# Mamba-2 mixer: the decay matrix and the skip term are divided anew among ScalarE, VectorE and GpSimd, and the token convolution and C·B steps are rescheduled

A Trainium2 kernel in raw Bass, reviewed for correctness before it was run.

## The reference

~~~python
import math
import jax
import jax.numpy as jnp
from jax import lax
import numpy as np
D_MODEL = 2048
BATCH = 1
SEQ = 256
DEPTH = 2
N_A = DEPTH // 2
N_B = DEPTH - N_A
EXPAND = 2
D_INNER = EXPAND * D_MODEL
SSM_HEAD_DIM = 64
N_SSM_HEADS = D_INNER // SSM_HEAD_DIM
D_STATE = 128
N_GROUPS = 8
HEADS_PER_GROUP = N_SSM_HEADS // N_GROUPS
CONV_W = 4
CONV_DIM = D_INNER + 2 * N_GROUPS * D_STATE
IN_DIM = D_INNER + CONV_DIM + N_SSM_HEADS
CHUNK = 128
DIFF_HEAD_DIM = 64
N_DIFF_HEADS = D_MODEL // (2 * DIFF_HEAD_DIM)
Q_BLOCK = 128
NUM_BUCKETS = 32
MAX_DISTANCE = 128
D_FF = 4 * D_MODEL
NORM_EPS = 1e-6
kernel_name = "yoco_mamba2_diffattn_block"
def rms_norm(x, w, eps=NORM_EPS):
    xf = x.astype(jnp.float32)
    y = xf * lax.rsqrt(jnp.mean(xf * xf, axis=-1, keepdims=True) + eps)
    return (y * w.astype(jnp.float32)).astype(x.dtype)
def sq_relu_mlp(u, w1, w2):
    return jnp.square(jax.nn.relu(u @ w1)) @ w2
def causal_depthwise_conv(x, w, b):
    out = lax.conv_general_dilated(
        x, w[:, None, :], window_strides=(1,), padding=[(CONV_W - 1, 0)],
        dimension_numbers=("NWC", "WIO", "NWC"), feature_group_count=x.shape[-1])
    return out + b
def ssd_chunked_scan(xs, dt, A, Bm, Cm):
    bsz, L = xs.shape[0], xs.shape[1]
    nc = L // CHUNK
    def to_chunks(t):
        return jnp.moveaxis(t.reshape((bsz, nc, CHUNK) + t.shape[2:]), 1, 0)
    causal = jnp.tril(jnp.ones((CHUNK, CHUNK), dtype=bool))[None, :, :, None, None]
    def step(state, inp):
        x, d, b, c = inp
        a = d * A
        cum = jnp.cumsum(a, axis=1)
        seg = cum[:, :, None] - cum[:, None, :]
        decay = jnp.where(causal, jnp.exp(jnp.where(causal, seg, 0.0)), 0.0)
        cb = jnp.einsum("bign,bjgn->bijg", c, b)
        y_intra = jnp.einsum("bijg,bijgr,bjgr,bjgrp->bigrp", cb, decay, d, x)
        y_inter = jnp.einsum("bign,bgrpn,bigr->bigrp", c, state, jnp.exp(cum))
        to_end = jnp.exp(cum[:, -1:] - cum) * d
        new_state = (state * jnp.exp(cum[:, -1])[..., None, None]
                     + jnp.einsum("bjgn,bjgr,bjgrp->bgrpn", b, to_end, x))
        return new_state, y_intra + y_inter
    state0 = jnp.zeros((bsz, N_GROUPS, HEADS_PER_GROUP, SSM_HEAD_DIM, D_STATE), jnp.float32)
    _, ys = lax.scan(step, state0, (to_chunks(xs), to_chunks(dt), to_chunks(Bm), to_chunks(Cm)))
    return jnp.moveaxis(ys, 0, 1).reshape(xs.shape)
def mamba2_mixer(u, in_proj, conv_w, conv_b, dt_bias, A_log, D_skip, gate_norm_w, out_proj):
    bsz, L, _ = u.shape
    zxbcdt = u @ in_proj
    z = zxbcdt[..., :D_INNER]
    xbc = zxbcdt[..., D_INNER:D_INNER + CONV_DIM]
    dt_raw = zxbcdt[..., D_INNER + CONV_DIM:]
    xbc = jax.nn.silu(causal_depthwise_conv(xbc, conv_w, conv_b))
    xs = xbc[..., :D_INNER].astype(jnp.float32).reshape(bsz, L, N_GROUPS, HEADS_PER_GROUP, SSM_HEAD_DIM)
    Bm = xbc[..., D_INNER:D_INNER + N_GROUPS * D_STATE].astype(jnp.float32).reshape(bsz, L, N_GROUPS, D_STATE)
    Cm = xbc[..., D_INNER + N_GROUPS * D_STATE:].astype(jnp.float32).reshape(bsz, L, N_GROUPS, D_STATE)
    dt = jax.nn.softplus(dt_raw.astype(jnp.float32) + dt_bias.astype(jnp.float32))
    dt = dt.reshape(bsz, L, N_GROUPS, HEADS_PER_GROUP)
    A = -jnp.exp(A_log.astype(jnp.float32)).reshape(N_GROUPS, HEADS_PER_GROUP)
    y = ssd_chunked_scan(xs, dt, A, Bm, Cm)
    y = y + D_skip.astype(jnp.float32).reshape(N_GROUPS, HEADS_PER_GROUP)[:, :, None] * xs
    y = y.reshape(bsz, L, D_INNER)
    g = y * jax.nn.silu(z.astype(jnp.float32))
    g = g.reshape(bsz, L, N_GROUPS, D_INNER // N_GROUPS)
    g = g * lax.rsqrt(jnp.mean(g * g, axis=-1, keepdims=True) + 1e-5)
    g = g.reshape(bsz, L, D_INNER) * gate_norm_w.astype(jnp.float32)
    return g.astype(u.dtype) @ out_proj
def t5_causal_bucket(dist):
    n = jnp.maximum(dist, 0)
    max_exact = NUM_BUCKETS // 2
    nf = jnp.maximum(n, 1).astype(jnp.float32)
    large = max_exact + (jnp.log(nf / max_exact) / math.log(MAX_DISTANCE / max_exact)
                         * (NUM_BUCKETS - max_exact)).astype(jnp.int32)
    large = jnp.minimum(large, NUM_BUCKETS - 1)
    return jnp.where(n < max_exact, n, large)
def diff_attention(u, k, v, w_q, lq1, lk1, lq2, lk2, subln_w, out_proj, rel_bias, lambda_init):
    bsz, S, _ = u.shape
    q = (u @ w_q).reshape(bsz, S, N_DIFF_HEADS, 2, DIFF_HEAD_DIM)
    lam = (jnp.exp(jnp.sum(lq1.astype(jnp.float32) * lk1.astype(jnp.float32)))
           - jnp.exp(jnp.sum(lq2.astype(jnp.float32) * lk2.astype(jnp.float32)))
           + lambda_init)
    scale = DIFF_HEAD_DIM ** -0.5
    kpos = jnp.arange(S, dtype=jnp.int32)
    def block(i):
        start = i * Q_BLOCK
        qb = lax.dynamic_slice_in_dim(q, start, Q_BLOCK, axis=1)
        logits = jnp.einsum("bqhcd,bkhcd->bhcqk", qb, k).astype(jnp.float32) * scale
        qpos = start + jnp.arange(Q_BLOCK, dtype=jnp.int32)
        dist = qpos[:, None] - kpos[None, :]
        bias = jnp.transpose(rel_bias[t5_causal_bucket(dist)], (2, 0, 1))
        logits = logits + bias.astype(jnp.float32)[None, :, None]
        logits = jnp.where((dist >= 0)[None, None, None], logits, -jnp.inf)
        p = jax.nn.softmax(logits, axis=-1)
        attn = p[:, :, 0] - lam * p[:, :, 1]
        return jnp.einsum("bhqk,bkhe->bqhe", attn.astype(v.dtype), v)
    o = lax.map(block, jnp.arange(S // Q_BLOCK))
    o = jnp.moveaxis(o, 0, 1).reshape(bsz, S, N_DIFF_HEADS, 2 * DIFF_HEAD_DIM)
    o = rms_norm(o, subln_w, eps=1e-5) * (1.0 - lambda_init)
    return o.reshape(bsz, S, D_MODEL) @ out_proj
def setup_inputs(seed: int = 0) -> dict:
    key = jax.random.key(seed)
    ks = jax.random.split(key, 32)
    f32 = jnp.float32
    def nrm(k, shape, fan_in):
        return jax.random.normal(k, shape, f32) * (fan_in ** -0.5)
    def gain(k, shape):
        return 1.0 + 0.05 * jax.random.normal(k, shape, f32)
    x = jax.random.normal(ks[0], (BATCH, SEQ, D_MODEL), f32)
    a_in_proj = nrm(ks[1], (N_A, D_MODEL, IN_DIM), D_MODEL)
    a_conv_w = nrm(ks[2], (N_A, CONV_W, CONV_DIM), CONV_W)
    a_conv_b = 0.01 * jax.random.normal(ks[3], (N_A, CONV_DIM), f32)
    dt0 = jnp.exp(jax.random.uniform(ks[4], (N_A, N_SSM_HEADS), f32, math.log(1e-3), math.log(1e-1)))
    a_dt_bias = dt0 + jnp.log(-jnp.expm1(-dt0))
    a_A_log = jnp.log(jax.random.uniform(ks[5], (N_A, N_SSM_HEADS), f32, 1.0, 16.0))
    a_D = gain(ks[6], (N_A, N_SSM_HEADS))
    a_gate_norm_w = gain(ks[7], (N_A, D_INNER))
    a_out_proj = nrm(ks[8], (N_A, D_INNER, D_MODEL), D_INNER)
    kv_norm_w = gain(ks[9], (D_MODEL,))
    w_k = nrm(ks[10], (D_MODEL, N_DIFF_HEADS * 2 * DIFF_HEAD_DIM), D_MODEL)
    w_v = nrm(ks[11], (D_MODEL, N_DIFF_HEADS * 2 * DIFF_HEAD_DIM), D_MODEL)
    rel_bias = 0.5 * jax.random.normal(ks[12], (NUM_BUCKETS, N_DIFF_HEADS), f32)
    b_w_q = nrm(ks[13], (N_B, D_MODEL, N_DIFF_HEADS * 2 * DIFF_HEAD_DIM), D_MODEL)
    b_lambda_q1 = 0.1 * jax.random.normal(ks[14], (N_B, DIFF_HEAD_DIM), f32)
    b_lambda_k1 = 0.1 * jax.random.normal(ks[15], (N_B, DIFF_HEAD_DIM), f32)
    b_lambda_q2 = 0.1 * jax.random.normal(ks[16], (N_B, DIFF_HEAD_DIM), f32)
    b_lambda_k2 = 0.1 * jax.random.normal(ks[17], (N_B, DIFF_HEAD_DIM), f32)
    b_subln_w = gain(ks[18], (N_B, 2 * DIFF_HEAD_DIM))
    b_out_proj = nrm(ks[19], (N_B, D_MODEL, D_MODEL), D_MODEL)
    norm_pre_mix = gain(ks[20], (DEPTH, D_MODEL))
    norm_post_mix = gain(ks[21], (DEPTH, D_MODEL))
    norm_pre_mlp = gain(ks[22], (DEPTH, D_MODEL))
    norm_post_mlp = gain(ks[23], (DEPTH, D_MODEL))
    mlp_w1 = nrm(ks[24], (DEPTH, D_MODEL, D_FF), D_MODEL)
    mlp_w2 = nrm(ks[25], (DEPTH, D_FF, D_MODEL), D_FF)
    return {
        "x": x,
        "a_in_proj": a_in_proj, "a_conv_w": a_conv_w, "a_conv_b": a_conv_b,
        "a_dt_bias": a_dt_bias, "a_A_log": a_A_log, "a_D": a_D,
        "a_gate_norm_w": a_gate_norm_w, "a_out_proj": a_out_proj,
        "kv_norm_w": kv_norm_w, "w_k": w_k, "w_v": w_v, "rel_bias": rel_bias,
        "b_w_q": b_w_q, "b_lambda_q1": b_lambda_q1, "b_lambda_k1": b_lambda_k1,
        "b_lambda_q2": b_lambda_q2, "b_lambda_k2": b_lambda_k2,
        "b_subln_w": b_subln_w, "b_out_proj": b_out_proj,
        "norm_pre_mix": norm_pre_mix, "norm_post_mix": norm_post_mix,
        "norm_pre_mlp": norm_pre_mlp, "norm_post_mlp": norm_post_mlp,
        "mlp_w1": mlp_w1, "mlp_w2": mlp_w2,
    }
def reference(x, a_in_proj, a_conv_w, a_conv_b, a_dt_bias, a_A_log, a_D, a_gate_norm_w, a_out_proj,
              kv_norm_w, w_k, w_v, rel_bias,
              b_w_q, b_lambda_q1, b_lambda_k1, b_lambda_q2, b_lambda_k2, b_subln_w, b_out_proj,
              norm_pre_mix, norm_post_mix, norm_pre_mlp, norm_post_mlp, mlp_w1, mlp_w2):
    bsz, S, _ = x.shape
    h = x
    k_shared = None
    v_shared = None
    for l in range(DEPTH):
        u = rms_norm(h, norm_pre_mix[l])
        if l < N_A:
            mix = mamba2_mixer(u, a_in_proj[l], a_conv_w[l], a_conv_b[l], a_dt_bias[l], a_A_log[l],
                               a_D[l], a_gate_norm_w[l], a_out_proj[l])
        else:
            if l == N_A:
                kv_in = rms_norm(h, kv_norm_w)
                k_shared = (kv_in @ w_k).reshape(bsz, S, N_DIFF_HEADS, 2, DIFF_HEAD_DIM)
                v_shared = (kv_in @ w_v).reshape(bsz, S, N_DIFF_HEADS, 2 * DIFF_HEAD_DIM)
            j = l - N_A
            lambda_init = 0.8 - 0.6 * math.exp(-0.3 * l)
            mix = diff_attention(u, k_shared, v_shared, b_w_q[j], b_lambda_q1[j], b_lambda_k1[j],
                                 b_lambda_q2[j], b_lambda_k2[j], b_subln_w[j], b_out_proj[j],
                                 rel_bias, lambda_init)
        h = h + rms_norm(mix, norm_post_mix[l])
        m = sq_relu_mlp(rms_norm(h, norm_pre_mlp[l]), mlp_w1[l], mlp_w2[l])
        h = h + rms_norm(m, norm_post_mlp[l])
    return h
_drawn_inputs = setup_inputs
def setup_inputs(seed=0):
    import zlib
    import numpy as np
    out = dict(_drawn_inputs(seed))
    spreads = {}
    factors = {'a_conv_b': 4.878, 'b_lambda_q1': 200.0, 'b_lambda_q2': 4.089}
    for name, (base, spread) in spreads.items():
        noise = np.random.default_rng([zlib.crc32(name.encode()), seed]).standard_normal(out[name].shape)
        drawn = base * np.exp(spread * noise) if base else spread * noise
        out[name] = jnp.asarray(drawn.astype(out[name].dtype))
    for name, factor in factors.items():
        out[name] = (out[name] * factor).astype(out[name].dtype)
    return out
~~~

## The kernel before

This version passed the check below.

Parts that the change does not touch are left out, as marked.

~~~python
from contextlib import ExitStack
import numpy as np
import concourse.bass as bass
from concourse import mybir
F32 = mybir.dt.float32
F32R = mybir.dt.float32r
I32 = mybir.dt.int32
BF16 = mybir.dt.bfloat16
ALU = mybir.AluOpType
ACT = mybir.ActivationFunctionType
AX = mybir.AxisListType.X
P = 128
D = 2048
S = 256
MT = S // P
DI = 2 * D
G = 8
R = 8
PD = 64
NS = 128
NH = G * R
TAPS = 4
# ... lines 23 to 26 left out
HEADS = 16
HG = 4
QG = HEADS // HG
DH = 64
FF = 4 * D
BLK = 512
KT = D // P
NT = D // BLK
PIECES = 4
BUCKETS = 32
MAX_DISTANCE = 128
LAMBDA_INIT = 0.8 - 0.6 * float(np.exp(-0.3))
MASKED = -1.0e30
LEAD = 4
SLAB = 1024
SMALL_LOADS = 9
RING = 4
UNIT = 512
X_PHASE, KV_PHASE, B_PHASE = 32, 32, (0, 0)
SLOT = SLAB + UNIT // 4
SHIFT = {"v": KV_PHASE // 4}
LOGIT_BANKS = ((2, 7), (3, 4))
MLP_TURNS = ((4, 7), (5, 5), (6, 6), (7, 7), (4, 4), (5, 5), (6, 6), (7, 7))
TURN_BANKS = (((3, 3), (4, 4), (5, 5), (6, 6), (2, 2), (7, 7), (3, 3), (4, 4)), MLP_TURNS,
              ((5, 7), (6, 6), (2, 2), (7, 7), (5, 5), (6, 6), (2, 2), (7, 7)), MLP_TURNS)
SPREAD_BANK = (None, 6, 2, 6)
AWAKE_BANK = 2
END_TURNED = ((1, 1024, 1536), (2, 1536, 1792))
END_PARTS = ((0, 0, 0, 512), (0, 1, 0, 512), (0, 2, 0, 512), (0, 3, 0, 512),
             (1, 0, 0, 512), (1, 1, 0, 512), (1, 2, 0, 512), (1, 3, 0, 256), (1, 3, 256, 512))
END_PART_BANKS = (0, 1, 2, 3, 4, 5, 6, 7, 0)
END_AWAKE = 14
X_PIECES = ((0, 256), (256, 512), (512, 1024), (1024, 1536), (1536, 2048))
X_PIECE = (0, 1, 2, 2, 3, 3, 4, 4)
H_PIECES = ((0, 128), (128, 256), (256, 512), (512, 1024), (1024, 1536), (1536, 2048))
H_PIECE = ((0, 1), (2, 2), (3, 3), (3, 3), (4, 4), (4, 4), (5, 5), (5, 5))
LAST_PARTS = ((0, 0, 512), (1, 0, 256), (1, 256, 512))
AWAKE, FIRST_AWAKE = 24, (10, 13, 4)
H_STEPS = MT * len(H_PIECES)
Y_SUMS = MT * NT + 1
SEED_BITS, SEED_SLOPE, SEED_PLUS = 0x5F1FFFF9, 0.703952253, 2.38924456
CUBIC = 0.375 ** 0.5
# ... lines 69 to 80 left out
USUAL_PLAN = Plan((-7, -7, 0, 0), (0, 1, 0, 1), (-7, -4, 0, 2), (-5, -2, 4, 6), (3, 5, 7, 9), (5, 7, 9, 11), (7, 9, 11, 13),
                  5, 6, (7, 2, 7, 2))
LAST_PLAN = Plan((-7, -7, 0, 2), (0, 1, 0, 0), (-7, -4, 0, 2), (-5, -2, 4, 6), (3, 5, 7, 9), (5, 7, 9, 11), (7, 9, 11, 13),
# ... lines 84 to 115 left out
class Tally:
    def __init__(self, engine, sem):
        self.engine, self.sem, self.base, self.k, self.at = engine, sem, 0, 0, 0
    def mark(self, ins):
        ins.then_inc(self.sem, 1)
        self.k += 1
    def wait(self, back=0):
        self.engine.wait_ge(self.sem, self.at + self.k - back)
    def enter(self, t, per):
        self.base, self.k = self.base + self.k, 0
        self.at = self.base + t * per
    def leave(self, trips, per):
        assert self.k == per, f"{self.k} marks in the loop body, not {per}"
        self.base, self.k = self.base + per * trips, 0
        self.at = self.base
def column_bcast(ap, n):
    return ap.unsqueeze(2).to_broadcast([ap.shape[0], ap.shape[1], n])
def piece(n):
    return slice(n * D // PIECES, (n + 1) * D // PIECES)
def build(nc, w, out):
# ... lines 136 to 139 left out
    END_K = 248
    FIRST_HELD = mlp1.first + 244
    END_SPLITS = {0: (244, 245), 1: (246,), 2: (247,), 3: (248,), 4: (249, 250), 5: (251,), 6: (252, 253), 7: (254, 255)}
# ... lines 143 to 146 left out
    MIX_FIRST = units(("xs", 5)) + units(("dt", 1)) + units(("xs", 8))[5:] + units(("bc", 4), ("z", 8))
    DT_SLAB = MIX_FIRST.index(("dt", 0))
    FIRST_TURNS = {0: (0, 1), 3: (4, 5), 4: (6, 7)}
    MIX_BODY = units(("xs", 8), ("bc", 4), ("acc", 8), ("z", 8))
    MIX_LAST = units(("xs", 8), ("bc", 4), ("z", 8), ("acc", 8))
    ACC = units(("acc", 8))
    MLP_FIRST = [(u, i) for i in range(3) for u in ("up", "next")] + units(("up", 8))[3:] + units(("next", 8))[3:]
    MLP_BODY = units(("acc0", 8), ("up0", 8), ("acc1", 8), ("up1", 8))
    MLP_LAST = units(("acc0", 8), ("acc1", 8))
    UP_BLOCK = {"up": 0, "next": 1, "up0": 2, "up1": 3}
    RS_SPREAD, RS_USED = ("next", 3), ("next", 4)
    MLP_X_TURNS = {("up", 0): 1, ("next", 0): 2, ("next", 1): 3, ("up", 2): 4, ("next", 2): 5, ("up", 3): 6, ("up", 4): 7}
    ATT_XK = {("q", 0): 1, ("q", 1): 2, ("q", 2): 3, ("q", 3): 4, ("q", 4): 5, ("q", 5): 6, ("q", 6): 7}
    ATT_X_TURNS = {("q", 0): 1, ("k", 0): 2, ("k", 1): 3, ("k", 2): 4, ("k", 3): 5, ("k", 4): 6, ("k", 5): 7}
    QKV = (("q", 8), ("k", 8), ("v", 8))
    QK_TURNED = [(u, i) for i in range(8) for u in ("q", "k")]
    ATT = (QK_TURNED + units(("v", 8)), units(*QKV, ("out0", 8)), units(*QKV), units(*QKV, ("out1", 8), ("out2", 8)))
    ATT_STARTS = tuple(sum(len(order) for order in ATT[:g]) for g in range(QG + 1))
    OUT_BLOCK = {"out0": 0, "out1": 1, "out2": 2}
    ADDED_BLOCKS = (0, 0, 1, 1)
    CB = {True: ("z", 1), False: ("acc", 3)}
    XS_CONV = {True: (("bc", 0), ("z", 1), ("z", 2), ("z", 4), ("z", 5)),
               False: (("bc", 0), ("acc", 0), ("acc", 1), ("acc", 2), ("acc", 3))}
    XS_SILU = {True: ("z", 6), False: ("acc", 4)}
    SILU_BC = {True: ("z", 0), False: ("acc", 0)}
    UP_BANKS = ((0, 1), (2, 3))
    OUT_BANKS, MLP_OUT_BANKS, MIX_OUT_BANKS, MIX_LAST_BANKS = (3, 5, 3, 5), (4, 6, 4, 6), (3, 5, 0, 5), (0, 3, 5, 0)
    BANKS_OF = {mix: MIX_OUT_BANKS, mlp0: MLP_OUT_BANKS, att: OUT_BANKS, mlp1: MLP_OUT_BANKS}
    LAST_BANKS = {mix: (5, 6, 7), mlp0: (6, 7, 0), att: (5, 6, 7), mlp1: (6, 7, 0)}
    DECAY = {True: ("z", 2), False: ("acc", 3)}
    INTRA = {True: ("z", 3), False: ("acc", 5)}
    ctx = ExitStack()
    with ctx:
        def sb(name, shape, dt=F32, stack=ctx):
            return stack.enter_context(nc.sbuf_tensor(name, shape, dt))
        rooms = {}
        def halves(name, shape, phase, stack=ctx):
            n = shape[1] * shape[2]
            room = stack.enter_context(nc.sbuf_tensor(name, [P, 2 * n + phase // 4], F32R, align_bytes=UNIT))
            rooms[name] = room
# ... lines 187 to 190 left out
        def sem(name):
            return ctx.enter_context(nc.semaphore(name))
# ... lines 193 to 228 left out
        ps = ctx.enter_context(nc.psum_tensor("ps", [P, 8, BLK], F32))
# ... lines 230 to 248 left out
        cumb_room = mem.enter_context(nc.sbuf_tensor("cumb", [P, 2 * 4 * S], F32R, align_bytes=UNIT))
# ... lines 250 to 292 left out
        cum_dram = nc.dram_tensor("cum_scratch", [NH, S], F32, kind="Internal").ap()
        bias_dram = nc.dram_tensor("bias_scratch", [HEADS, P + S], F32, kind="Internal").ap()
# ... lines 295 to 310 left out
        xk_hi, xk_lo, rs_spread, rs_row_ready = sem("xk_hi"), sem("xk_lo"), sem("rs_spread"), sem("rs_row_ready")
        dve_chain, act_chain, pool_chain = sem("dve_chain"), sem("act_chain"), sem("pool_chain")
        dt_rows = sem("dt_rows")
        dt_done, dt_v, dt_e, dt_l, da_ready, cum_done, cum_ready = (
            sem("dt_done"), sem("dt_v"), sem("dt_e"), sem("dt_l"), sem("da_ready"), sem("cum_done"), sem("cum_ready"))
        cumt_done, cumt_ready, expd_ready = sem("cumt_done"), sem("cumt_ready"), sem("expd_ready")
        cpar_ready, gcum_ready = sem("cpar_ready"), sem("gcum_ready")
        pre_ready, conv_done, silu_done = sem("pre_ready"), sem("conv_done"), sem("silu_done")
        seg_done, decay_done = sem("seg_done"), sem("decay_done")
        cb_done, xs_ready, m_scaled, cb_ready, mt_ready = (
            sem("cb_done"), sem("xs_ready"), sem("m_scaled"), sem("cb_ready"), sem("mt_ready"))
        xs_conv, conv_w_in = sem("xs_conv"), sem("conv_w_in")
        later_in = [None] + [sem(f"later_in{k}") for k in range(1, TAPS)]
        y_done, zs_ready = sem("y_done"), sem("zs_ready")
        gated, g_sq, g_added, g_summed, sums_read, ecb_ready = (
            sem("gated"), sem("g_sq"), sem("g_added"), sem("g_summed"), sem("sums_read"), sem("ecb_ready"))
        q_copied, k_copied, v_copied = sem("q_copied"), sem("k_copied"), sem("v_copied")
        lg_done, lg_ready, ex_ready, at_ready, at_t, at_copied = (
            sem("lg_done"), sem("lg_ready"), sem("ex_ready"), sem("at_ready"), sem("at_t"), sem("at_copied"))
        o_done, o_sq, o_ready, ot_done = sem("o_done"), sem("o_sq"), sem("o_ready"), sem("ot_done")
# ... lines 331 to 419 left out
        def _(pool):
# ... lines 421 to 426 left out
            chain.mark(g_.memset(causal[:, :], 1.0))
            chain.wait()
            g_.affine_select(out=ident[:, :], in_=ident[:, :], compare_op=ALU.not_equal, fill=1.0, base=0,
                             pattern=[[-1, P]], channel_multiplier=1)
# ... lines 431 to 445 left out
            chain.mark(last)
            chain.wait()
            pool.dma_start(bias_dram, bias_row[:, :]).then_inc(bias_out, 16)
            def conv_weights(g):
                cols = bass.ds(g * BLK, BLK)
                pool.dma_start(conv_w, w["a_conv_w"][0][:, cols].partition_broadcast(P)).then_inc(conv_w_in, 16)
                pool.dma_start(conv_b[:, :], w["a_conv_b"][0, cols].partition_broadcast(P)).then_inc(conv_w_in, 16)
            def shift(g):
# ... lines 454 to 458 left out
                for k in range(1, TAPS):
                    pool.dma_start(later[k][k:, :, :], taken[0:P - k, 1:, :]).then_inc(later_in[k], 16)
                    pool.dma_start(later[k][0:k, :, :], taken[P - k:, 0:MT, :]).then_inc(later_in[k], 16)
            def zero_y(r):
                pool.wait_ge(x_lo, KT // 2 * (r + 1))
# ... lines 464 to 469 left out
            def sum_squares(g):
                pool.wait_ge(g_sq, g)
                chain.mark(g_.tensor_tensor(out=zs[:, 0:2, :], in0=zs[:, 0:2, :], in1=zs[:, 2:4, :], op=ALU.add))
                chain.wait()
                g_.tensor_tensor(out=zs[:, 0, :], in0=zs[:, 0, :], in1=zs[:, 1, :], op=ALU.add).then_inc(g_added, 1)
            def group(g):
                if above(g):
                    pool.wait_ge(xs_conv, g)
                    pool.wait_ge(silu_done, g)
                for f, at0 in enumerate((32 + g, 40 + g)):
                    for tp in range(TAPS + 1):
                        col = P * (1 + tp // 2) + 48 * (tp % 2)
                        last = g_.tensor_copy(cpar[:, tp, f:f + 1], par[:, bass.ds(col + at0, 1)])
                last.then_inc(cpar_ready, 1)
                if above(g):
                    conv_weights(g)
                if above(g):
                    pool.wait_ge(ecb_ready, g)
                else:
                    pool.wait_ge(expd_ready, 1)
                if not above(g):
                    pool.wait_ge(heads_in, 48)
                    g_.tensor_tensor(out=todend[:, :], in0=todend[:, :], in1=dt[:, 0, :], op=ALU.mult)
                g_.tensor_copy(gdt[:, :, :], dt[:, :, bass.ds(g * R, R)])
                chain.mark(g_.tensor_copy(gskip[:, :], hd[:, 2, bass.ds(g * R, R)]))
                chain.wait()
                chain.mark(g_.tensor_tensor(out=skip[:, :, :], in0=ident[:, :].unsqueeze(1).to_broadcast([P, R, P]),
                                            in1=column_bcast(gskip[:, :], P), op=ALU.mult))
                g_.tensor_copy(gcum[:, :, :], cum[:, :, bass.ds(g * R, R)]).then_inc(gcum_ready, 1)
                if not above(g):
                    pool.wait_ge(cumt_ready, 1)
                    pool.dma_start(cum_dram, cumt[0:NH, :]).then_inc(cum_out, 16)
                    pool.wait_ge(cum_out, 16)
                src = cum_dram[bass.ds(g * R, R), :].rearrange("r s -> (r s)").partition_broadcast(P)
                pool.dma_start(cumb[:, :, :].rearrange("p r s -> p (r s)"), src).then_inc(cumb_in, 16)
                if above(g):
                    sum_squares(g)
                shift(g)
                chain.wait()
                for c in range(MT):
                    pool.wait_ge(m_scaled, 2 * g + c + 1)
                    g_.tensor_tensor(out=m[:, c, :, :], in0=m[:, c, :, :], in1=skip[:, :, :], op=ALU.add).then_inc(mt_ready, 1)
                pool.wait_ge(xs_ready, g + 1)
                g_.tensor_tensor(out=xe[:, :].rearrange("p (r d) -> p r d", r=R),
                                 in0=xs[:, 0, :].rearrange("p (r d) -> p r d", r=R),
                                 in1=column_bcast(todend[:, bass.ds(g * R, R)], PD), op=ALU.mult).then_inc(xe_ready, 1)
            conv_weights(0)
            pool.wait_ge(par_ready, 2)
            group(0)
            zero_y(0)
            with pool.Fori(0, G - 1) as t:
                chain.enter(t, 4)
                group(t + 1)
            chain.leave(G - 1, 4)
            pool.wait_ge(xs_conv, G)
            pool.dma_start(postw[:, :], w["norm_post_mix"][0].partition_broadcast(P)).then_inc(postw_in, 16)
            sum_squares(G)
            next_postw(1, w["norm_post_mlp"][0])
            zero_y(1)
            next_postw(2, w["norm_post_mix"][1])
            def tab_load(g):
                src = bass.AP(tensor=bias_dram.tensor, offset=g * (HG * (P + S)) + 1,
                              ap=[[1, P], [P + S, HG], [1, S]])
# ... lines 533 to 543 left out
            for nt in range(2):
                cols = slice(nt * BLK, (nt + 1) * BLK)
                pool.wait_ge(y_sq, Y_SUMS * 3 + nt + 1)
                g_.tensor_tensor(out=y[:, 0, cols], in0=y[:, 0, cols], in1=postw[:, cols], op=ALU.mult).then_inc(end_first, 1)
        @block.scalar
        def _(act):
# ... lines 550 to 613 left out
            def take_root(total, count):
                act.wait_ge(summed, count)
                sc.activation(root, total, ACT.Sqrt, scale=1.0 / D).then_inc(rooted, 1)
            act.wait_ge(rows_cleared, 2)
            act.dma_start(par_rows[0:32, 0, :], w["norm_pre_mix"].rearrange("l (r c) -> (l r) c", c=P)).then_inc(norm_in, 16)
# ... lines 619 to 629 left out
            def scale_x(n):
                lo, hi = X_PIECES[n]
                act.wait_ge(x_scaled[1], MT)
                for t in range(MT):
                    sc.activation(y[:, t, lo:hi], h[:, t, lo:hi], ACT.Copy, scale=rsh[:, t:t + 1]).then_inc(x_scaled[n], 1)
            split(mix.slab(0))
            x_halves(0, (0, 1), 0)
# ... lines 637 to 643 left out
            def first_step(unit, i):
                if unit == "xs" and i < 2:
                    x_halves(0, ((4,), (5, 6, 7))[i], 0)
                if (unit, i) == ("xs", 5):
# ... lines 648 to 650 left out
                    sc.activation(tmp[:, 1, :, :], tmp[:, 0, :, :], ACT.Exp, scale=-1.0)
                    sc.activation(hd[:, 1, :], hd[:, 1, :], ACT.Exp).then_inc(dt_e, 1)
                    act.wait_ge(dt_l, 1)
                    sc.activation(tmp[:, 3, :, :], tmp[:, 2, :, :], ACT.Ln).then_inc(dt_e, 1)
# ... lines 655 to 657 left out
                if (unit, i) == ("bc", 1):
                    act.wait_ge(cum_ready, 1)
                    sc.activation(todend[:, :], todend[:, :], ACT.Exp).then_inc(expd_ready, 1)
                    act.wait_ge(lam_ready, 1)
                    sc.activation(neglam[:, 2:4], neglam[:, 0:2], ACT.Exp).then_inc(lam_e, 1)
            def mix_step(first, g, unit, i):
                z_first = first or is_last(g, G)
# ... lines 665 to 682 left out
                                  ACT.Copy).then_inc(pre_ready, 1)
                if (unit, i) == XS_SILU[z_first]:
                    act.wait_ge(xs_conv, g + 1)
                    sc.activation(xs[:, :, :], xs[:, :, :], ACT.Silu).then_inc(xs_ready, 1)
                if (unit, i) == SILU_BC[z_first]:
                    act.wait_ge(conv_done, g + 1)
                    for f in range(2):
                        last = sc.activation(conv[:, f, :], conv[:, f, :], ACT.Silu, bias=cpar[:, TAPS, f:f + 1])
                    last.then_inc(silu_done, 1)
                if (unit, i) == DECAY[z_first]:
                    act.wait_ge(seg_done, g + 1)
                    for c in range(MT):
                        sc.activation(m[:, c, :, :], m[:, c, :, :], ACT.Exp).then_inc(decay_done, 1)
                    for half in range(2):
                        rows = slice(half * PD, (half + 1) * PD)
                        last = sc.activation(ecb[rows, :, :], cumb[rows, half::2, P:], ACT.Exp)
                    last.then_inc(ecb_ready, 1)
                if (unit, i) == ("z", 7):
                    sc.activation(zs[:, :, :].rearrange("p (b f) s -> p b (f s)", b=2), ps[:, 3:5, :], ACT.Silu).then_inc(zs_ready, 1)
            def steps(ph, first_k, order, body, t=0, per=0, urgent=False, early=None):
                for k, (unit, i) in enumerate(order):
                    ahead = ph.slab(first_k + k + LEAD, t, per)
# ... lines 705 to 722 left out
            def mlp(ph, r, col):
# ... lines 724 to 759 left out
                for n, (t, nt, lo, hi) in enumerate(END_PARTS):
# ... lines 761 to 767 left out
                    if n in (NT - 1, len(END_PARTS) - 1):
                        act.wait_ge(summed, r + 2 + t)
                        sc.activation(root[:, t:t + 1], sum_y[:, t:t + 1], ACT.Sqrt, scale=1.0 / D).then_inc(rooted, 1)
            mlp(mlp0, 1, 32)
            def attend(j, p, plan=USUAL_PLAN):
                for i in range(HG):
# ... lines 774 to 789 left out
                    if j == plan.turn_out[i]:
                        act.wait_ge(ot_done, n + 1)
                        sc.activation(att_b[p][0][:, i, :], ps[:, plan.turned_banks[i], 0:S], ACT.Copy, scale=subw[:, :]).then_inc(b_hi, 1)
            def att_step(first, g, unit, i):
                if first and (unit, i) == ("q", 7):
# ... lines 795 to 827 left out
        def _(dve):
            chain = Tally(dve, dve_chain)
            ve = nc.vector
            def split(s, lo=0):
                dve.wait_ge(hi_ready, s.n + 1)
                hi, low = slot_of(s, lo)
                ve.tensor_tensor(out=low, in0=raw_of(s), in1=hi.bitcast(F32),
                                 op=ALU.subtract).then_inc(lo_ready, 1)
            def link(ins):
                chain.mark(ins)
                chain.wait()
            def inverse_rms(dst, src, n, eps, halves=range(MT)):
                def each(ins):
                    for t in halves:
                        chain.wait(back=len(halves) - 1)
                        chain.mark(ins(slice(t, t + 1)))
                def times_square(out, scale):
                    each(lambda c: ve.scalar_tensor_tensor(out=out[:, c], in0=dst[:, c], scalar=scale[:, c], in1=dst[:, c],
                                                           op0=ALU.mult, op1=ALU.mult))
# ... lines 847 to 850 left out
                for out, by in ((rs_x, 1.0), (rs_h, -SEED_SLOPE), (rs_k, CUBIC)):
                    chain.mark(ve.tensor_scalar(out[:, ts], src[:, ts], by / n, by * eps, ALU.mult, ALU.add))
                chain.wait(back=2)
                chain.mark(ve.tensor_scalar(dst[:, ts].bitcast(I32), rs_x[:, ts].bitcast(I32), -0.5, float(SEED_BITS),
                                            ALU.mult, ALU.add))
                chain.wait()
                times_square(rs_a, rs_h)
                plus_times(dst, rs_a, SEED_SLOPE * SEED_PLUS, dst)
                times_square(rs_a, rs_k)
                plus_times(rs_a, rs_a, -1.25 / CUBIC, rs_a)
                plus_times(dst, rs_a, 1.875, dst)
                chain.wait()
            def inverse_by_root(dst, total, sums, count, halves=range(MT)):
                ts = slice(halves[0], halves[-1] + 1)
# ... lines 865 to 869 left out
                for t in halves:
                    c = slice(t, t + 1)
                    chain.mark(ve.scalar_tensor_tensor(out=rs_a[:, c], in0=rs_x[:, c], scalar=rs_h[:, c], in1=rs_x[:, c],
                                                       op0=ALU.mult, op1=ALU.mult))
                chain.wait()
                link(ve.scalar_tensor_tensor(out=dst[:, ts], in0=rs_a[:, ts], scalar=1.5, in1=rs_x[:, ts], op0=ALU.add, op1=ALU.mult))
            def diagonal(rs, done):
                for t in range(MT):
                    ve.tensor_scalar(diag[:, t, :], ident[:, :], rs[:, t:t + 1], None, ALU.mult).then_inc(done, 1)
            def steps(ph, first_k, order, body, t=0, per=0, urgent=False, early=None, late=None):
                for k, (unit, i) in enumerate(order):
# ... lines 881 to 901 left out
            def add_output(ph, b, i, banks=OUT_BANKS):
# ... lines 903 to 907 left out
                if ph is mix:
# ... lines 909 to 912 left out
                    return
                ve.tensor_tensor(out=cols, in0=cols, in1=ps[:, bank:bank + 2, :], op=ALU.add).then_inc(acc_added, 1)
            def inverse_rms_of_h(r):
                dve.wait_ge(h_sq, MT * PIECES * (r + 1))
# ... lines 917 to 961 left out
            def residual(r, n):
                lo, hi = H_PIECES[n]
                dve.wait_ge(yw_ready, NT * r + lo // BLK + 1)
                for t in range(MT):
                    ve.scalar_tensor_tensor(out=h[:, t, lo:hi], in0=y[:, t, lo:hi], scalar=rsy[:, t:t + 1],
                                            in1=h[:, t, lo:hi], op0=ALU.mult, op1=ALU.add).then_inc(h_new, 1)
            def y_factor(r, nt):
                weigh_y(r, nt, (0,))
# ... lines 970 to 993 left out
            def end_add(n):
                t, nt, lo, hi = END_PARTS[n]
                cols = y[:, t, nt * BLK + lo:nt * BLK + hi]
                dve.wait_ge(end_part, n + 1)
                ve.tensor_tensor(out=cols, in0=cols, in1=ps[:, END_PART_BANKS[n], lo:hi], op=ALU.add).then_inc(end_added, 1)
            def end_weigh(n):
                t, nt, lo, hi = END_PARTS[n]
# ... lines 1001 to 1006 left out
            def end_residual(n, weighed, count):
# ... lines 1008 to 1010 left out
                ve.scalar_tensor_tensor(out=h[:, t, cols], in0=y[:, t, cols], scalar=rsy[:, t:t + 1], in1=h[:, t, cols],
                                        op0=ALU.mult, op1=ALU.add).then_inc(end_h, 1)
            def last_norm():
                dve.wait_ge(postw_in, 16 * 4)
# ... lines 1015 to 1035 left out
                end_factor(1)
                ve.tensor_scalar(diag[:, 1, :], ident[:, :], rsy[:, 1:2], None, ALU.mult).then_inc(end_diag, 1)
                end_residual(4, end_weighed, 3)
                end_weigh(8)
# ... lines 1040 to 1074 left out
            def time_steps():
# ... lines 1076 to 1084 left out
                dve.wait_ge(dt_e, 1)
                ve.tensor_scalar(tmp[:, 2, :, :], tmp[:, 1, :, :], 1.0, None, ALU.add).then_inc(dt_l, 1)
                dve.wait_ge(dt_l, 1)
                link(ve.tensor_scalar(tmp[:, 0, :, :], tmp[:, 2, :, :], 1.0, None, ALU.is_equal))
# ... lines 1089 to 1118 left out
            def mix_cum():
                dve.wait_ge(cum_done, 1)
                link(ve.tensor_copy(cum[:, :, :], ps[:, 7, 0:2 * NH].rearrange("p (c n) -> p c n", c=MT)))
                ve.tensor_tensor(out=todend[:, :], in0=ps[:, 7, 2 * NH:3 * NH], in1=cum[:, 0, :],
                                 op=ALU.subtract).then_inc(cum_ready, 1)
            def convolve_tokens(first, g, n):
                def bcast(row):
                    return row.unsqueeze(1).to_broadcast([P, MT, BLK])
                if n == 0:
                    dve.wait_ge(pre_ready, 3 * g + 2)
                    dve.wait_ge(conv_w_in, 32 * (g + 1))
                    if not first:
                        dve.wait_ge(y_done, g)
                    chain.mark(ve.tensor_tensor(out=xs[:, :, :], in0=taken[:, 1:, :], in1=bcast(conv_w[:, TAPS - 1, :]), op=ALU.mult))
                elif n < TAPS:
                    dve.wait_ge(later_in[n], 32 * (g + 1))
                    link(ve.tensor_tensor(out=later[n], in0=later[n], in1=bcast(conv_w[:, TAPS - 1 - n, :]), op=ALU.mult))
                    chain.mark(ve.tensor_tensor(out=xs[:, :, :], in0=xs[:, :, :], in1=later[n], op=ALU.add))
                else:
                    chain.wait()
                    ve.tensor_tensor(out=xs[:, :, :], in0=xs[:, :, :], in1=bcast(conv_b[:, :]), op=ALU.add).then_inc(xs_conv, 1)
            def convolve(first, g):
                lo, hi = 0, 2
                dve.wait_ge(cpar_ready, g + 1)
                dve.wait_ge(pre_ready, 3 * g + 3)
                if not first:
                    dve.wait_ge(cb_done, g)
                for f in range(lo, hi):
                    chain.mark(ve.tensor_scalar(conv[:, f, :], pre[:, f, 0:S], cpar[:, 0, f:f + 1], None, ALU.mult))
                for tap in range(1, TAPS):
                    for f in range(lo, hi):
                        chain.wait(back=hi - lo - 1)
                        ins = ve.scalar_tensor_tensor(
                            out=conv[:, f, :], in0=pre[:, f, tap:tap + S], scalar=cpar[:, tap, f:f + 1],
# ... lines 1153 to 1157 left out
            def mix_step(first, g, unit, i):
                z_first = first or is_last(g, G)
                if first:
                    first_step(unit, i)
                group = g + 1 if unit == "acc" else g
                if ((unit, i) == ("xs", 3) and not first) or ((unit, i) == ("acc", 3) and is_last(g, G)):
                    dve.wait_ge(b_hi, group)
                    block_lo(*((last_b if unit == "acc" else (bhi[0], blo[0]))))
                if (unit, i) == ("xs", 6) and not first:
                    gate_factor(g)
                if (unit, i) == (("z", 0) if first else ("xs", 4)):
                    dve.wait_ge(cumb_in, 16 * (g + 1))
                    dve.wait_ge(gcum_ready, g + 1)
                    if not first:
                        dve.wait_ge(y_done, g)
                    for c in range(MT):
                        for r in range(R):
                            last = ve.tensor_scalar(m[:, c, r, :], cumb[:, r, c * P:(c + 1) * P], gcum[:, c, r:r + 1], 0.0,
                                                    ALU.subtract, ALU.min)
                    last.then_inc(seg_done, 1)
                if (unit, i) == ("bc", 3):
                    convolve(first, g)
                if (unit, i) in XS_CONV[z_first]:
                    convolve_tokens(first, g, XS_CONV[z_first].index((unit, i)))
                if unit == "acc":
                    add_output(mix, g - 1, i, MIX_LAST_BANKS if is_last(g, G) else MIX_OUT_BANKS)
                if (unit, i) == CB[z_first]:
                    dve.wait_ge(cb_done, g + 1)
                    ve.tensor_copy(cbx[:, :], ps[:, 2, P:2 * P])
                    ve.tensor_tensor(out=cbm[:, :, :], in0=ps[:, 2, :].rearrange("p (c i) -> p c i", i=P)[:, 0:3:2, :],
                                     in1=causal[:, :].unsqueeze(1).to_broadcast([P, MT, P]), op=ALU.mult)\
                        .then_inc(cb_ready, 1)
                if (unit, i) == INTRA[z_first]:
                    dve.wait_ge(cb_ready, g + 1)
                    for c in range(MT):
                        dve.wait_ge(decay_done, 2 * g + c + 1)
                        for r in range(R):
                            last = ve.scalar_tensor_tensor(out=m[:, c, r, :], in0=m[:, c, r, :], scalar=gdt[:, c, r:r + 1],
                                                           in1=cbm[:, c, :], op0=ALU.mult, op1=ALU.mult)
                        last.then_inc(m_scaled, 1)
                if (unit, i) == ("z", 7):
                    dve.wait_ge(y_done, g + 1)
                    dve.wait_ge(ecb_ready, g + 1)
                    within = ps[:, 5:7, :].rearrange("p b (f s) -> p (b f) s", f=2)
                    carried = later3[:, 1, :].rearrange("p (f i) -> p f i", f=4)
                    link(ve.tensor_tensor(out=carried, in0=ps[:, 2, :].rearrange("p (f i) -> p f i", f=4), in1=ecb, op=ALU.mult))
                    chain.mark(ve.tensor_tensor(out=carried, in0=carried, in1=within[:, :, P:], op=ALU.add))
                    dve.wait_ge(zs_ready, g + 1)
                    ve.tensor_tensor(out=yg[:, :, 0:P], in0=within[:, :, 0:P], in1=zs[:, :, 0:P], op=ALU.mult)
                    chain.wait()
                    ve.tensor_tensor(out=yg[:, :, P:], in0=carried, in1=zs[:, :, P:], op=ALU.mult).then_inc(gated, 1)
            steps(mix, 0, MIX_FIRST, lambda u, i: mix_step(True, 0, u, i), early=dt_out)
            dve.wait_ge(y_zeroed, 1)
            with dve.Fori(0, G - 2) as t:
                chain.enter(t, 30)
                steps(mix, 21, MIX_BODY, lambda u, i: mix_step(False, t + 1, u, i), t, 28)
            chain.leave(G - 2, 30)
            steps(mix, 189, MIX_LAST, lambda u, i: mix_step(False, G - 1, u, i))
            gate_factor(G)
            steps(mix, 217, ACC, lambda u, i: last_output(mix, 0, i), urgent=True,
                  early=lambda u, i: weigh_first(0, i), late=lambda: weigh_y(0, 1))
            boundary(0, mlp0, 32)
            def mlp(ph, r, col):
                def unit_sums(which, b):
                    if above(b, 1):
                        dve.wait_ge(u_low, 14 * (r // 2) + b - 1)
# ... lines 1224 to 1231 left out
                def unit_lo(which, b):
# ... lines 1233 to 1236 left out
                    for n in range(2):
                        chain.wait(back=1 - n)
                        last = ve.tensor_tensor(
                            out=blo[which][:, 2 * n:2 * n + 2, :].rearrange("p f s -> p (f s)"), in0=sq[:, n, :],
# ... lines 1241 to 1288 left out
            def attend(j, p, plan=USUAL_PLAN):
                for i in range(HG):
                    n = HG * p + i
                    if j == plan.logits[i]:
# ... lines 1293 to 1296 left out
                        for t, cols, bias in ((1, slice(0, S), tab[:, i, ::-1]), (0, slice(S, S + P), tab[:, i, P - 1::-1])):
# ... lines 1298 to 1300 left out
                            chain.mark(last)
                        chain.wait(back=1)
                        ve.tensor_reduce(nmax[i % 2][:, 0:2], l[:, :, 0:S], AX, ALU.max, negate=True)
                        chain.wait()
                        ve.tensor_reduce(nmax[i % 2][:, 2:4], l[:, :, S:], AX, ALU.max, negate=True).then_inc(lg_ready, 1)
                    if j == plan.weigh[i]:
# ... lines 1307 to 1316 left out
                        for q, cols in enumerate((slice(0, S), slice(S, S + P))):
                            chain.wait(back=1 - q)
                            last = ve.scalar_tensor_tensor(out=a[:, cols], in0=l[:, 0, cols], scalar=rinv[:, 2 * q:2 * q + 1],
                                                           in1=l[:, 1, cols], op0=ALU.mult, op1=ALU.add)
# ... lines 1321 to 1332 left out
            def att_step(first, g, unit, i):
# ... lines 1334 to 1350 left out
                if (unit, i) == ("k", 7):
                    if first:
                        dve.wait_ge(rs_row_ready, 2)
                    ve.tensor_tensor(out=kt_[:, :, :], in0=ps[:, 3:5, :].rearrange("p b (f s) -> p (b f) s", f=2),
                                     in1=rs_row[:, :].unsqueeze(1).to_broadcast([P, HG, S]), op=ALU.mult).then_inc(k_copied, 1)
                if unit == "v":
                    attend(i - 8, g)
# ... lines 1358 to 1372 left out
        def _(pe):
# ... lines 1374 to 1521 left out
            pe.wait_ge(norm_in, 16)
            te.transpose(ps[:, 2, 0:32], par_rows[0:32, 0, :], ident[0:32, 0:32]).then_inc(par_t, 1)
            for n in range(2):
                pe.wait_ge(h_sq, MT * (PIECES - 2 + n))
# ... lines 1526 to 1531 left out
            def b_by_c(g):
                pe.wait_ge(silu_done, g + 1)
                te.matmul(ps[:, 2, 0:2 * P], conv[:, 0, 0:P], conv[:, 1, :], start=True, stop=True, skip_group_check=True)
                te.matmul(ps[:, 2, 2 * P:3 * P], conv[:, 0, P:], conv[:, 1, P:], start=True, stop=True,
                          skip_group_check=True).then_inc(cb_done, 1)
            def mix_step(first, g, unit, i, s):
                last_group = is_last(g, G)
# ... lines 1539 to 1582 left out
                if (unit, i) == ("z", 7):
                    if not first:
                        pe.wait_ge(acc_added, 4 * added)
                    pe.wait_ge(xs_ready, g + 1)
                    for c in range(MT):
                        pe.wait_ge(mt_ready, 2 * g + c + 1)
                        for r in range(R):
                            col = (r // 2 % 2) * S + c * P
                            te.matmul(ps[r % 2 * PD:(r % 2 + 1) * PD, 5 + r // 4, col:col + P], xs[:, c, r * PD:(r + 1) * PD],
                                      m[:, c, r, :], start=True, stop=True, skip_group_check=True)
                    pe.wait_ge(cb_ready, g + 1)
                    pe.wait_ge(xe_ready, g + 1)
                    for f in range(4):
# ... lines 1596 to 1788 left out
INPUTS = ["x", "a_in_proj", "a_conv_w", "a_conv_b", "a_dt_bias", "a_A_log", "a_D", "a_gate_norm_w", "a_out_proj",
# ... lines 1790 to 1792 left out
def kernel(**inputs):
# ... lines 1794 to 1797 left out
    for name in INPUTS:
        arrays[name] = np.ascontiguousarray(inputs[name])
        aps[name] = nc.dram_tensor(name, arrays[name].shape, mybir.dt.from_np(arrays[name].dtype),
                                   kind="ExternalInput").ap()
    out = nc.dram_tensor("out", (1, S, D), F32, kind="ExternalOutput").ap()
# ... lines 1803 to 1805 left out
~~~

## The change

The change evens out engine load in the mixer. ScalarE now forms the decay exponent as `Relu(gcum - cumb)` and exponentiates it with `scale=-1.0`, in place of VectorE's subtract-and-min. VectorE takes over from GpSimd the addition of the skip diagonal, right after it scales `m`. The token convolution is cut into eight short steps, and the C·B masking and the scaling of `m` move into the `z` steps, so that VectorE's work is spread over the group.

~~~diff
--- before.py
+++ after.py
@@ -163,19 +163,20 @@
     ATT = (QK_TURNED + units(("v", 8)), units(*QKV, ("out0", 8)), units(*QKV), units(*QKV, ("out1", 8), ("out2", 8)))
     ATT_STARTS = tuple(sum(len(order) for order in ATT[:g]) for g in range(QG + 1))
     OUT_BLOCK = {"out0": 0, "out1": 1, "out2": 2}
     ADDED_BLOCKS = (0, 0, 1, 1)
-    CB = {True: ("z", 1), False: ("acc", 3)}
-    XS_CONV = {True: (("bc", 0), ("z", 1), ("z", 2), ("z", 4), ("z", 5)),
-               False: (("bc", 0), ("acc", 0), ("acc", 1), ("acc", 2), ("acc", 3))}
-    XS_SILU = {True: ("z", 6), False: ("acc", 4)}
+    CB = {True: ("z", 3), False: ("z", 3)}
+    XS_CONV = {True: (("bc", 0), ("z", 0), ("z", 0), ("z", 1), ("z", 1), ("z", 2), ("z", 2), ("z", 3)),
+               False: (("bc", 0), ("acc", 0), ("acc", 2), ("acc", 4), ("acc", 6), ("z", 0), ("z", 1), ("z", 2))}
+    XS_SILU = {True: ("z", 6), False: ("z", 4)}
     SILU_BC = {True: ("z", 0), False: ("acc", 0)}
     UP_BANKS = ((0, 1), (2, 3))
     OUT_BANKS, MLP_OUT_BANKS, MIX_OUT_BANKS, MIX_LAST_BANKS = (3, 5, 3, 5), (4, 6, 4, 6), (3, 5, 0, 5), (0, 3, 5, 0)
     BANKS_OF = {mix: MIX_OUT_BANKS, mlp0: MLP_OUT_BANKS, att: OUT_BANKS, mlp1: MLP_OUT_BANKS}
     LAST_BANKS = {mix: (5, 6, 7), mlp0: (6, 7, 0), att: (5, 6, 7), mlp1: (6, 7, 0)}
+    SEG_FIRST, SEG = (("z", 0), ("z", 1)), (("xs", 4), ("xs", 6))
     DECAY = {True: ("z", 2), False: ("acc", 3)}
-    INTRA = {True: ("z", 3), False: ("acc", 5)}
+    INTRA = (("z", 4), ("z", 5))
     ctx = ExitStack()
     with ctx:
         def sb(name, shape, dt=F32, stack=ctx):
             return stack.enter_context(nc.sbuf_tensor(name, shape, dt))
@@ -316,10 +317,10 @@
         cumt_done, cumt_ready, expd_ready = sem("cumt_done"), sem("cumt_ready"), sem("expd_ready")
         cpar_ready, gcum_ready = sem("cpar_ready"), sem("gcum_ready")
         pre_ready, conv_done, silu_done = sem("pre_ready"), sem("conv_done"), sem("silu_done")
         seg_done, decay_done = sem("seg_done"), sem("decay_done")
-        cb_done, xs_ready, m_scaled, cb_ready, mt_ready = (
-            sem("cb_done"), sem("xs_ready"), sem("m_scaled"), sem("cb_ready"), sem("mt_ready"))
+        cb_done, xs_ready, skip_ready, cb_ready, mt_ready = (
+            sem("cb_done"), sem("xs_ready"), sem("skip_ready"), sem("cb_ready"), sem("mt_ready"))
         xs_conv, conv_w_in = sem("xs_conv"), sem("conv_w_in")
         later_in = [None] + [sem(f"later_in{k}") for k in range(1, TAPS)]
         y_done, zs_ready = sem("y_done"), sem("zs_ready")
         gated, g_sq, g_added, g_summed, sums_read, ecb_ready = (
@@ -484,18 +485,19 @@
                 if above(g):
                     conv_weights(g)
                 if above(g):
                     pool.wait_ge(ecb_ready, g)
+                    pool.wait_ge(mt_ready, 2 * g)
                 else:
                     pool.wait_ge(expd_ready, 1)
                 if not above(g):
                     pool.wait_ge(heads_in, 48)
                     g_.tensor_tensor(out=todend[:, :], in0=todend[:, :], in1=dt[:, 0, :], op=ALU.mult)
                 g_.tensor_copy(gdt[:, :, :], dt[:, :, bass.ds(g * R, R)])
                 chain.mark(g_.tensor_copy(gskip[:, :], hd[:, 2, bass.ds(g * R, R)]))
                 chain.wait()
-                chain.mark(g_.tensor_tensor(out=skip[:, :, :], in0=ident[:, :].unsqueeze(1).to_broadcast([P, R, P]),
-                                            in1=column_bcast(gskip[:, :], P), op=ALU.mult))
+                g_.tensor_tensor(out=skip[:, :, :], in0=ident[:, :].unsqueeze(1).to_broadcast([P, R, P]),
+                                 in1=column_bcast(gskip[:, :], P), op=ALU.mult).then_inc(skip_ready, 1)
                 g_.tensor_copy(gcum[:, :, :], cum[:, :, bass.ds(g * R, R)]).then_inc(gcum_ready, 1)
                 if not above(g):
                     pool.wait_ge(cumt_ready, 1)
                     pool.dma_start(cum_dram, cumt[0:NH, :]).then_inc(cum_out, 16)
@@ -505,11 +507,8 @@
                 if above(g):
                     sum_squares(g)
                 shift(g)
                 chain.wait()
-                for c in range(MT):
-                    pool.wait_ge(m_scaled, 2 * g + c + 1)
-                    g_.tensor_tensor(out=m[:, c, :, :], in0=m[:, c, :, :], in1=skip[:, :, :], op=ALU.add).then_inc(mt_ready, 1)
                 pool.wait_ge(xs_ready, g + 1)
                 g_.tensor_tensor(out=xe[:, :].rearrange("p (r d) -> p r d", r=R),
                                  in0=xs[:, 0, :].rearrange("p (r d) -> p r d", r=R),
                                  in1=column_bcast(todend[:, bass.ds(g * R, R)], PD), op=ALU.mult).then_inc(xe_ready, 1)
@@ -517,11 +516,11 @@
             pool.wait_ge(par_ready, 2)
             group(0)
             zero_y(0)
             with pool.Fori(0, G - 1) as t:
-                chain.enter(t, 4)
+                chain.enter(t, 3)
                 group(t + 1)
-            chain.leave(G - 1, 4)
+            chain.leave(G - 1, 3)
             pool.wait_ge(xs_conv, G)
             pool.dma_start(postw[:, :], w["norm_post_mix"][0].partition_broadcast(P)).then_inc(postw_in, 16)
             sum_squares(G)
             next_postw(1, w["norm_post_mlp"][0])
@@ -688,12 +687,23 @@
                     act.wait_ge(conv_done, g + 1)
                     for f in range(2):
                         last = sc.activation(conv[:, f, :], conv[:, f, :], ACT.Silu, bias=cpar[:, TAPS, f:f + 1])
                     last.then_inc(silu_done, 1)
+                if (unit, i) in (SEG_FIRST if first else SEG):
+                    c = (SEG_FIRST if first else SEG).index((unit, i))
+                    if c == 0:
+                        act.wait_ge(cumb_in, 16 * (g + 1))
+                        act.wait_ge(gcum_ready, g + 1)
+                        if not first:
+                            act.wait_ge(y_done, g)
+                    for r in range(R):
+                        last = sc.activation(m[:, c, r, :], cumb[:, r, c * P:(c + 1) * P], ACT.Relu, bias=gcum[:, c, r:r + 1],
+                                             scale=-1.0)
+                    last.then_inc(seg_done, 1)
                 if (unit, i) == DECAY[z_first]:
-                    act.wait_ge(seg_done, g + 1)
                     for c in range(MT):
-                        sc.activation(m[:, c, :, :], m[:, c, :, :], ACT.Exp).then_inc(decay_done, 1)
+                        act.wait_ge(seg_done, 2 * g + c + 1)
+                        sc.activation(m[:, c, :, :], m[:, c, :, :], ACT.Exp, scale=-1.0).then_inc(decay_done, 1)
                     for half in range(2):
                         rows = slice(half * PD, (half + 1) * PD)
                         last = sc.activation(ecb[rows, :, :], cumb[rows, half::2, P:], ACT.Exp)
                     last.then_inc(ecb_ready, 1)
@@ -1129,12 +1139,15 @@
                     dve.wait_ge(conv_w_in, 32 * (g + 1))
                     if not first:
                         dve.wait_ge(y_done, g)
                     chain.mark(ve.tensor_tensor(out=xs[:, :, :], in0=taken[:, 1:, :], in1=bcast(conv_w[:, TAPS - 1, :]), op=ALU.mult))
-                elif n < TAPS:
-                    dve.wait_ge(later_in[n], 32 * (g + 1))
-                    link(ve.tensor_tensor(out=later[n], in0=later[n], in1=bcast(conv_w[:, TAPS - 1 - n, :]), op=ALU.mult))
-                    chain.mark(ve.tensor_tensor(out=xs[:, :, :], in0=xs[:, :, :], in1=later[n], op=ALU.add))
+                elif n % 2 == 1 and n < 2 * TAPS - 1:
+                    k = n // 2 + 1
+                    dve.wait_ge(later_in[k], 32 * (g + 1))
+                    chain.mark(ve.tensor_tensor(out=later[k], in0=later[k], in1=bcast(conv_w[:, TAPS - 1 - k, :]), op=ALU.mult))
+                elif n < 2 * TAPS - 1:
+                    chain.wait()
+                    chain.mark(ve.tensor_tensor(out=xs[:, :, :], in0=xs[:, :, :], in1=later[n // 2], op=ALU.add))
                 else:
                     chain.wait()
                     ve.tensor_tensor(out=xs[:, :, :], in0=xs[:, :, :], in1=bcast(conv_b[:, :]), op=ALU.add).then_inc(xs_conv, 1)
             def convolve(first, g):
@@ -1164,38 +1177,31 @@
                     dve.wait_ge(b_hi, group)
                     block_lo(*((last_b if unit == "acc" else (bhi[0], blo[0]))))
                 if (unit, i) == ("xs", 6) and not first:
                     gate_factor(g)
-                if (unit, i) == (("z", 0) if first else ("xs", 4)):
-                    dve.wait_ge(cumb_in, 16 * (g + 1))
-                    dve.wait_ge(gcum_ready, g + 1)
-                    if not first:
-                        dve.wait_ge(y_done, g)
-                    for c in range(MT):
-                        for r in range(R):
-                            last = ve.tensor_scalar(m[:, c, r, :], cumb[:, r, c * P:(c + 1) * P], gcum[:, c, r:r + 1], 0.0,
-                                                    ALU.subtract, ALU.min)
-                    last.then_inc(seg_done, 1)
                 if (unit, i) == ("bc", 3):
                     convolve(first, g)
-                if (unit, i) in XS_CONV[z_first]:
-                    convolve_tokens(first, g, XS_CONV[z_first].index((unit, i)))
+                for n in range(2 * TAPS):
+                    if (unit, i) == XS_CONV[z_first][n]:
+                        convolve_tokens(first, g, n)
                 if unit == "acc":
                     add_output(mix, g - 1, i, MIX_LAST_BANKS if is_last(g, G) else MIX_OUT_BANKS)
                 if (unit, i) == CB[z_first]:
                     dve.wait_ge(cb_done, g + 1)
                     ve.tensor_copy(cbx[:, :], ps[:, 2, P:2 * P])
                     ve.tensor_tensor(out=cbm[:, :, :], in0=ps[:, 2, :].rearrange("p (c i) -> p c i", i=P)[:, 0:3:2, :],
                                      in1=causal[:, :].unsqueeze(1).to_broadcast([P, MT, P]), op=ALU.mult)\
                         .then_inc(cb_ready, 1)
-                if (unit, i) == INTRA[z_first]:
+                if (unit, i) in INTRA:
+                    c = INTRA.index((unit, i))
                     dve.wait_ge(cb_ready, g + 1)
-                    for c in range(MT):
-                        dve.wait_ge(decay_done, 2 * g + c + 1)
-                        for r in range(R):
-                            last = ve.scalar_tensor_tensor(out=m[:, c, r, :], in0=m[:, c, r, :], scalar=gdt[:, c, r:r + 1],
-                                                           in1=cbm[:, c, :], op0=ALU.mult, op1=ALU.mult)
-                        last.then_inc(m_scaled, 1)
+                    dve.wait_ge(skip_ready, g + 1)
+                    dve.wait_ge(decay_done, 2 * g + c + 1)
+                    for r in range(R):
+                        last = ve.scalar_tensor_tensor(out=m[:, c, r, :], in0=m[:, c, r, :], scalar=gdt[:, c, r:r + 1],
+                                                       in1=cbm[:, c, :], op0=ALU.mult, op1=ALU.mult)
+                    link(last)
+                    ve.tensor_tensor(out=m[:, c, :, :], in0=m[:, c, :, :], in1=skip[:, :, :], op=ALU.add).then_inc(mt_ready, 1)
                 if (unit, i) == ("z", 7):
                     dve.wait_ge(y_done, g + 1)
                     dve.wait_ge(ecb_ready, g + 1)
                     within = ps[:, 5:7, :].rearrange("p b (f s) -> p (b f) s", f=2)
@@ -1208,11 +1214,11 @@
                     ve.tensor_tensor(out=yg[:, :, P:], in0=carried, in1=zs[:, :, P:], op=ALU.mult).then_inc(gated, 1)
             steps(mix, 0, MIX_FIRST, lambda u, i: mix_step(True, 0, u, i), early=dt_out)
             dve.wait_ge(y_zeroed, 1)
             with dve.Fori(0, G - 2) as t:
-                chain.enter(t, 30)
+                chain.enter(t, 32)
                 steps(mix, 21, MIX_BODY, lambda u, i: mix_step(False, t + 1, u, i), t, 28)
-            chain.leave(G - 2, 30)
+            chain.leave(G - 2, 32)
             steps(mix, 189, MIX_LAST, lambda u, i: mix_step(False, G - 1, u, i))
             gate_factor(G)
             steps(mix, 217, ACC, lambda u, i: last_output(mix, 0, i), urgent=True,
                   early=lambda u, i: weigh_first(0, i), late=lambda: weigh_y(0, 1))
~~~

## The check

The check is the build for the chip, then a run in the instruction-level simulator with its race detector on. The run must end, and the outputs must be finite and agree with the reference within bounds. The ways it can end:

A. it passes
B. a data race: two accesses to the same memory (SBUF, PSUM or DRAM) that nothing orders, a PSUM bank conflict among them
C. a semaphore race: a wait that different increments can meet, or an increment or clear that is not ordered with a wait and can change what the wait sees
D. deadlock or hang: instructions wait on each other for ever, whether the build finds the cycle, the simulator stops, or the run times out
E. NaN or inf turns up in an output or on the way
F. wrong values: finite, but they differ from the reference by more than the check allows
G. a read of memory that was never written or still holds another tile's data, or an access out of bounds
H. the build refuses the kernel: no space, an operand or instruction that the hardware rules do not allow, or a check of the builder such as low-precision accumulation
I. the chip stops the program with an error

## The review, before the run

**`m`.** It is now written by ACT (Relu, Exp) and then by DVE (scale, add), and read by PE.
- In a later group, ACT's first write waits `y_done >= g`. PE raised that after it had waited on `mt_ready`, so both PE's reads and DVE's writes of the previous group are ordered before it.
- Relu to Exp on ACT goes through `seg_done`, two per group, waited as `2 * g + c + 1`. `SEG_FIRST` (z0, z1) precedes DECAY at z2. `SEG` (xs4, xs6) precedes acc3 in the body and z2 in the last group.
- Exp to DVE goes through `decay_done`. The scale-to-add dependency on DVE has `link(last)`.
- PE waits `mt_ready` at `2 * g + c + 1`, and DVE raises it twice per group.

**`cumb` and `gcum`.** ACT is now the only reader. It waits `cumb_in` 16(g+1) and `gcum_ready` g+1. Pool overwrites both only after `ecb_ready >= g`, which follows the Relus in ACT order. The last group's ScalarE reads also precede its later output work.

**`gdt` and `skip`.** DVE no longer waits `gcum_ready`. `skip_ready >= g + 1` replaces it: `gdt` is copied before the `gskip` copy and its chain wait, and `skip` comes after. Before rewriting either tile, Pool waits `mt_ready >= 2 * g`, which covers both additions of every earlier group.

**`xe`.** Pool lost its `m_scaled` wait. `xs_ready >= g+1` still implies `xs_conv >= g+1`. DVE's n = 0 step had waited `y_done >= g` by then, so PE has finished with the old `xe`.

**`ecb`.** ACT lost its wait on DVE's segment step. `conv_done >= g + 1` (acc0 in the body, z0 in the first and last groups) still precedes DECAY. It puts DVE's z7 read of the previous group before the overwrite.

**Convolution steps.** Both schedules have eight entries.
- n = 1, 3, 5 scale `later[1..3]`; n = 2, 4, 6 wait on the chain and add; n = 7 falls through to the bias.
- `later3` is reused as `carried` only at z7, after n = 6.
- The DMA refill follows `xs_conv >= g` and, through `sum_squares`, the gated squares.
- `conv_w` is refilled only after `xs_conv`.

**PSUM bank 2.** C·B is now made and read there at z3. The carried matmuls in the same bank wait `cb_ready`. The next `b_by_c` waits `silu_done`, which follows `conv_done` and so DVE's z7 read. No visible write falls between.

**Counts.**
- DVE body: the convolution still marks 1+3+3 = 7, and the two `link` calls add 2, so 30 becomes 32.
- Pool: the `skip` mark goes, so 4 becomes 3. `gskip` and `sum_squares` give two, and the old assertion implies one in the elided `shift`.

**Deadlock.**
- Group 0: ACT at z0 needs `cumb_in`, hence `expd_ready` (ACT at bc1) and `cumt_ready`. DVE used to block on the same DMA at its own z0, so that chain could already finish before z0.
- Later groups: ACT at xs4 needs Pool past `mt_ready >= 2g` (DVE z5 of the previous group) and PE's z7. Neither needs ACT beyond xs4.
- The cumb DMA is issued before `sum_squares`, so it does not wait on `g_sq`.
- In the body, ACT's z4 waits for DVE's z2; in the first and last groups z6 waits for z3. PE's z7 needs DVE's z3 and z5. All point backwards in step order.

**Numerics.** exp(-relu(a-b)) equals exp(min(b-a, 0)). The exponent is never positive, so Exp cannot overflow. The Trainium skill's "ScalarE: Activation LUTs" gives scale and bias as one fused multiply-add and lists relu in every table set. Causal masking still comes from `cbm`.

**Legality.** The bias is a [P,1] column. DVE's new add reads two SBUF tiles over the same partitions. GpSimd touches no PSUM.

**Least trust.** Elided aliases of `later[1]`, `later[2]` and `skip`, whose lifetimes or readers changed, and the elided place of the `cumt` copy relative to ACT's new wait at z0.

A 0.84, B 0.06, C 0.01, D 0.04, E 0.01, F 0.02, G 0.005, H 0.01, I 0.005

Forecast: A

## The result

The version passed the check. It also gave the right result on a Trainium2 chip.

## Which parts matter

Each of these was run through the same check:

- the change without its part at lines 521 to 695 (from `chain.enter(t, 4)`) of the kernel before: was refused by the build ("AssertionError: 3 marks in the loop body, not 4 /   line 1798, in kernel: build(nc, aps, out) /   line 420, in build: @block.gpsimd")
- the change without its part at lines 1133 to 1181 (from `elif n < TAPS:`) of the kernel before: failed with a data race ("RaceCondition: Single-core race (core 0) / WRITE(m) without proper synchronization with prior op WRITE(m) which is Activation instruction #65, but this WRITE is only synchronized with Activation instructions through #62. / Prior Instruction I-1503 : ACT Activation wait:S[gcum_ready]>=1 out=[dt.float32@m_set:[[2048, 128], [1, 128]]] in=[dt.float32@cumb_set:[[2048, 128], [1, 128]], dt.float32@gcum_set:[[16, 128], [1, 1]], -1, 0] func=ActivationFunctionType.Relu ")

## Why

**The outcome.** The check passed with its race detector on, and the chip result was right. The two runs with a part left out bear on two places; the rest is read from the code.

**One maker of the decay exponent in `m`.** Before, VectorE wrote `m` first. Now ScalarE does, with `ACT.Relu, bias=gcum[:, c, r:r + 1]`. The part at lines 1133 to 1181 removes VectorE's old block and also holds the new token convolution steps. Without that part the check reported a race: a "WRITE(m)" against a prior Relu, "only synchronized with Activation instructions through #62". The racing writer is not printed. The restored `ve.tensor_scalar(m[:, c, r, :], ...)` is the likely one, since it waits on `cumb_in` and `gcum_ready` but on no ScalarE semaphore that follows the Relus. The message shows that the detector does watch `m`.

**Hand-overs of `m` within a group.** Relu to Exp goes through `act.wait_ge(seg_done, 2 * g + c + 1)`, with two increments per group. A wait left at `g + 1` would be met in group 0 by the first half alone (not run). Exp to VectorE goes through `dve.wait_ge(decay_done, 2 * g + c + 1)`, scale to add through `link(last)`, and add to TensorE through `mt_ready`, again two per group.

**`m` between groups.** ScalarE waits `y_done` at `g` before the first Relu of a later group. TensorE's step ("z", 7) waits on the `mt_ready` count of each chunk before that chunk's matmuls on `m`.

**`gdt` and `skip`.** Pool used to stay behind VectorE through its `m_scaled` wait, which is gone. `pool.wait_ge(mt_ready, 2 * g)` replaces it. `ecb_ready >= g` would not do: ScalarE raises it at DECAY, which comes earlier in step order than VectorE's steps z4 and z5 of that group. The previous trip's `xs_ready` would not do either, as the VectorE wait shown in front of it is `xs_conv`, raised at z2 or z3. Without the new wait, Pool could rewrite both tiles under VectorE's reads (not run). In the other direction, `skip_ready` covers `gdt` too, since that copy precedes the `gskip` copy and its chain wait.

**Marks in the loops.** `enter` and `leave` set the base for the next waits. Without the part at lines 521 to 695 the build stopped with "3 marks in the loop body, not 4". That confirms that Pool now makes three. On VectorE, seven convolution marks stay and two `link` calls are added, so 30 becomes 32. The build accepted that number.

**Convolution.** Steps n = 2, 4, 6 and 7 begin with `chain.wait()`, so each addition follows both its scaling and the previous write of `xs`. `carried` reuses `later3` at z7, after n = 6.

**Bank 2 and `ecb`.** C·B is made and read in bank 2 at z3, and TensorE waits `cb_ready` before going on in z7. ScalarE's rewrite of `ecb` still follows `conv_done`, hence VectorE's previous z7.

**Numerics.** exp(-relu(a - b)) equals exp(min(b - a, 0)), so the exponent never becomes positive.

**Not settled.** No run removes one wait at a time, so which waits are strictly needed is a reading. The omitted lines, the `cumt` copy among them, are vouched for only by the pass and the chip run. Nothing shown says whether the new division is faster.

## On a chip

This version also gave the right result on a Trainium2 chip, so the usual gap is closed for the runs made; how many there were is not shown. The Trainium skill's "GPSIMD Engine Reference" says that consecutive Pool instructions are no barrier between the Q7 cores, and its PSUM page says that two engines on one bank and quadrant at once raise an error. The code guards the visible places with semaphores, but nothing shown measures how wide the margins are.

## The review in hindsight

The forecast was right. The deciding step was to ask, for each wait that went away, what else it had been holding back. For `gdt` and `skip` the review found `mt_ready >= 2 * g`; for `xe`, the path `xs_ready`, `xs_conv`, `y_done`; for `ecb`, the path through `conv_done`. The last is easy to miss, because ScalarE lost its wait on VectorE's segment step in a line that never mentions `ecb`.

Its counts held up as well. It derived three Pool marks, using the old assertion to infer one in the omitted `shift`, and the build message with that part left out says the same number.

One argument was thinner than the rest. The first-group deadlock was closed with "DVE used to block on the same DMA at its own z0". That shows the chain could finish while VectorE waited; with ScalarE as the waiter, the chain must also need nothing from ScalarE at or after its z0. The review checked `expd_ready` at bc1 and could not see the `cumt` copy, and it did name that copy among the places of least trust. The pass settled it.

## What to carry to other kernels

When work moves from one engine to another, take the old writer out in the same change. Here, leaving out the part that removes VectorE's old block gave a race on `m`.
List every wait that the change deletes, and for each buffer it protected, even by the way, find the wait that protects it now.
When a semaphore goes from one to two increments per trip, rewrite every wait on it. When a marked instruction is added to a loop body or taken from it, recount the marks of its chain: the build refused 4 where the body made 3.
